# A change to a kernel

A Trainium2 kernel in raw Bass. Each change is traced through the code before it is run; then its result is given, and at the end why.

## The inputs

From the reference program:

~~~python
D_MODEL = 2048
BATCH = 1
SEQ = 256
DEPTH = 1
N_META = 16
CHUNK = 64
NORM_EPS = 1e-6
NEG_BIG = -1e30
F_FLOOR = 1e-12
BRANCH_WIDTH = 1024
N_BRANCH = 3
A_HEADS = 8
A_DK = 128
A_DV = BRANCH_WIDTH // A_HEADS
B_HEADS = 4
B_DQK = 128
B_DV = BRANCH_WIDTH // B_HEADS
B_CONV = 4
C_HEADS = 16
C_DH = BRANCH_WIDTH // C_HEADS
C_DECAY_RANK = 64
C_ICLR_RANK = 64
C_LN_EPS = 64e-5
SPLITS = (
    A_HEADS * A_DK, A_HEADS * A_DK, BRANCH_WIDTH, BRANCH_WIDTH,
    B_HEADS * B_DQK, B_HEADS * B_DQK, BRANCH_WIDTH, BRANCH_WIDTH,
    B_HEADS, B_HEADS, BRANCH_WIDTH,
    BRANCH_WIDTH, BRANCH_WIDTH, BRANCH_WIDTH, C_DECAY_RANK, C_ICLR_RANK,
    BRANCH_WIDTH,
    D_MODEL, D_MODEL, D_MODEL,
)
N_IN = sum(SPLITS)
C_SHIFT_WIDTH = 3 * BRANCH_WIDTH + C_DECAY_RANK + C_ICLR_RANK
_first_inputs = first_inputs
_narrow_inputs = first_inputs
DEPTH_2 = 2
D_MIX = 2 * D_MODEL
EPS = 1e-6
POOL_WIDTH = D_MIX // 4
POOL_WINDOWS = (2, 4, 8, 16)
POOL_GROUP = POOL_WIDTH // 4
def setup_inputs(seed=0):
    out = dict(first_inputs(seed))
    for name, value in second_inputs(seed + 1).items():
        if name != "x":
            out[name + "_2"] = value
    return out
def setup_inputs(seed=0):
    import zlib
    import numpy as np
    out = dict(_drawn_inputs(seed))
    spreads = {}
    factors = {'meta_tokens_2': 8.0,
     'pre_norm_w_2': 6.095,
     'post_norm_w_2': 8.0,
     'pool_scale_2': 8.0,
     'conv_b_2': 64.0,
     'dt_bias_2': 4.188,
     'a_log_2': 15.417,
     'd_skip_2': 64.0,
     'ssd_norm_w_2': 64.0}
    for name, (base, spread) in spreads.items():
        noise = np.random.default_rng([zlib.crc32(name.encode()), seed]).standard_normal(out[name].shape)
        drawn = base * np.exp(spread * noise) if base else spread * noise
        out[name] = jnp.asarray(drawn.astype(out[name].dtype))
    for name, factor in factors.items():
        out[name] = (out[name] * factor).astype(out[name].dtype)
    return out
~~~

## The kernel

This version passes the check below. Parts that the changes do not touch are left out, as marked.

~~~python
from contextlib import ExitStack
import numpy as np
import concourse.bass as bass
from concourse import mybir
ALU = mybir.AluOpType
ACT = mybir.ActivationFunctionType
F32 = mybir.dt.float32
U8 = mybir.dt.uint8
AX_X = mybir.AxisListType.X
P = 128
D = 2048
KT = D // P
SEQ, META = 256, 16
T = SEQ + META
TT = [(0, 128), (128, 128), (256, 16)]
# ... lines 16 to 70 left out
def vector_columns(stacks):
    at = {}
    for g, stack in enumerate(stacks):
# ... lines 74 to 81 left out
lb_in lb_exp tok_ready hg_exp hg_in hg_m ml_act ml_in ml_pe rk_act rk_in rk_pe rk_tok rk_free ups_in exp_in exp_used conv_in sq_in sq_done sq_sum meta2_in p2_in pw_in rope_in ssd_done act_pe score_ready score_masked top_ready keep_ready relu_ready relu_used b2_act b2_in b2_pe out_ready out_done
""".split()
def rope_tables():
    out = []
    for d in (128, 64):
        rot = d // 4
        half = rot // 2
        inv = np.power(np.float32(500000.0), -(np.arange(half, dtype=np.float32) * np.float32(2.0) / np.float32(rot)))
        ang = np.arange(T, dtype=np.float32)[None, :] * inv.astype(np.float32)[:, None]
        cos, sin = np.ones((d, T), np.float32), np.zeros((d, T), np.float32)
        cos[:half] = cos[half:rot] = np.cos(ang)
        sin[:half] = -np.sin(ang)
        sin[half:rot] = np.sin(ang)
# ... lines 95 to 97 left out
for _n, _stack in enumerate(PV2):
    _row = 0
    for _name, _rows in _stack:
        STACKS2.append((_name, _rows, _n * P, _row))
# ... lines 102 to 115 left out
def build(nc, ins, out):
# ... lines 117 to 119 left out
    with ctx:
# ... lines 121 to 157 left out
        work_full, work_free = S["work_full"], S["work_free"]
# ... lines 159 to 253 left out
        def section_act(act, n, dst, function=ACT.Copy, scale=1.0, first=0):
            t0 = tiles["act"].go(8 * n) - 8 * n
            with act.Fori(0, n) as i:
                for j in range(8):
                    act.wait_ge(proj_full, i * 8 + (t0 + j + 1))
                    act.activation(dst[:, bass.ds(i * 8 + j, 1), first:T], bank[j % 2][:, first:T].unsqueeze(1), function,
                                   scale=scale).then_inc(proj_free, 1)
# ... lines 261 to 267 left out
        def rms_root_act(act, first=0):
            row = sm[:, first:T]
            act.preload_act_table(ACT.Ln)
            act.activation(row, norm_bank(act)[:, first:T], ACT.Ln, bias=eps[:, 0:1]).then_inc(work_free, 1)
            act.drain()
            act.activation(row, row, ACT.Exp, scale=-0.5).then_inc(S["rms_rstd"], 1)
# ... lines 274 to 291 left out
        def gates_act(act, n):
            for _ in range(n):
# ... lines 294 to 297 left out
                act.activation(hT[:, t % KT, META:T], bank[t % 2][:, META:T], ACT.Exp, scale=-1.0).then_inc(proj_free, 1)
# ... lines 299 to 373 left out
        def hgrn_act(act):
# ... lines 375 to 377 left out
            act.activation(real(g[4]), real(q), ACT.Exp, scale=-1.0).then_inc(S["hg_exp"], 1)
            section_act(act, 1, f)
            act.drain()
            act.activation(flat(g[5]), flat(f), ACT.Exp, scale=-1.0).then_inc(S["hg_exp"], 1)
            section_act(act, 1, g[2])
            act.wait_ge(S["hg_in"], 1)
            act.activation(flat(g[4]), flat(f), ACT.Exp).then_inc(S["hg_exp"], 1)
# ... lines 385 to 387 left out
            act.activation(real(g[6]), real(g[3]), ACT.Exp, scale=-1.0).then_inc(S["hg_exp"], 1)
            gates_act(act, 2)
            act.wait_ge(S["stack_zero"], 3)
            for i, (t0, n) in enumerate(TT):
                for half in range(2):
                    u = turns["act"].go()
                    act.wait_ge(turn_full, u)
                    act.activation(tok3[0:n, i, 512 * half:512 * half + 512], tbank(u)[0:n, :], ACT.Copy)\
# ... lines 396 to 399 left out
            for n, m in enumerate(ENDS + [None]):
# ... lines 401 to 407 left out
                act.activation(me, se, ACT.Exp)
                act.activation(mo, po, ACT.Exp).then_inc(S["hg_exp"], 1)
# ... lines 410 to 423 left out
            for part in (slice(0, 2), slice(2, W8)):
                act.activation(real(g[2])[:, part], real(g[2])[:, part], ACT.Exp, scale=-0.5).then_inc(S["hg_exp"], 1)
# ... lines 426 to 434 left out
        def hgrn_pe(pe):
# ... lines 436 to 438 left out
            for i, (t0, n) in enumerate(TT):
                for half in range(2):
                    u = turns["pe"].go()
                    pe.wait_ge(turn_free, u)
                    for j in range(4):
                        mm = pe.transpose(tbank(u)[0:n, j * P:(j + 1) * P], g[2][:, 4 * half + j, t0:t0 + n], eye)
# ... lines 445 to 447 left out
            for n, m in enumerate([0] + ENDS + [None]):
# ... lines 449 to 485 left out
        def hgrn_dve(v):
# ... lines 487 to 490 left out
            v.tensor_tensor(lt, raw, raw, ALU.subtract).then_inc(S["lb_in"], 1)
# ... lines 492 to 496 left out
            v.tensor_tensor(lb, lt, lt, ALU.subtract)
# ... lines 498 to 546 left out
            for n, m in enumerate(ENDS + [None]):
# ... lines 548 to 584 left out
        def to_tokens_pe(pe, src):
            for i, (t0, n) in enumerate(TT):
                for half in range(2):
                    u = turns["pe"].go()
                    pe.wait_ge(turn_free, u)
                    for j in range(4):
                        mm = pe.transpose(tbank(u)[0:n, j * P:(j + 1) * P], src[:, 4 * half + j, t0:t0 + n], eye)
                    mm.then_inc(turn_full, 1)
        def to_tokens_act(act):
            for i, (t0, n) in enumerate(TT):
                for half in range(2):
                    u = turns["act"].go()
                    act.wait_ge(turn_full, u)
                    act.activation(tok3[0:n, i, 512 * half:512 * half + 512], tbank(u)[0:n, :], ACT.Copy)\
# ... lines 599 to 618 left out
        def mlstm_pe(pe):
# ... lines 620 to 629 left out
            for i, (t0, n) in enumerate(TT):
# ... lines 631 to 634 left out
            for h in range(B_HEADS):
# ... lines 636 to 642 left out
                for (at, t0), (_, n) in zip(E_AT, TT):
# ... lines 644 to 649 left out
                for out_tile in range(3):
                    u = work["pe"].go()
                    pe.wait_ge(work_free, u)
                    for i, (t0, n) in enumerate(TT):
# ... lines 654 to 665 left out
        def mlstm_act(act):
            c = ml["act"]
            section_act(act, 2, G[:, 0:2].rearrange("p a b t -> p (a b) t"))
            section_act(act, 1, g[2], ACT.Exp, -1.0, META)
            act.wait_ge(S["ml_in"], c["in"].go())
            act.activation(flat(g[4]), flat(g[5]), ACT.Exp, scale=-1.0).then_inc(S["ml_act"], 1)
# ... lines 672 to 676 left out
            act.activation(ROWS[:, TMP, :], ROWS[:, TMP, :], ACT.Exp, scale=-1.0)
            act.drain()
            act.activation(ROWS[:, TMP, :], ROWS[:, TMP, :], ACT.Ln, bias=1.0).then_inc(S["ml_act"], 1)
            act.activation(real(g[6]), real(g[3]), ACT.Exp, scale=-1.0).then_inc(S["ml_act"], 1)
# ... lines 681 to 683 left out
            for h in range(B_HEADS):
                act.wait_ge(S["ml_in"], c["in"].go())
                sc = mlsc[h % 2]
                act.activation(sc[:, 0:416], sc[:, 0:416], ACT.Exp, scale=-1.0)
                act.activation(sc[0:16, 416:E_END], sc[0:16, 416:E_END], ACT.Exp, scale=-1.0)
                act.activation(mlm[h % 2], mlm[h % 2], ACT.Exp, scale=-1.0)
# ... lines 690 to 699 left out
            act.activation(g[0][:, 0:4], g[0][:, 0:4], ACT.Exp, scale=-0.5).then_inc(S["ml_act"], 1)
            gates_act(act, 1)
        def mlstm_dve(v):
# ... lines 703 to 733 left out
            v.tensor_tensor(ROWS[:, LF, :], ROWS[:, LF, :], ROWS[:, TMP, :], ALU.subtract)
# ... lines 735 to 737 left out
            v.tensor_tensor(ROWS[:, IG, :], ROWS[:, IG, :], ROWS[:, B_, :], ALU.subtract)
# ... lines 739 to 752 left out
            for h in range(B_HEADS):
# ... lines 754 to 756 left out
                for i, (t0_, n) in enumerate(TT):
                    at = E_AT[i][0]
                    ins_ = v.tensor_scalar(sc[0:n, at:at + T - t0_], wbank(u)[0:n, t0_:T], gcol[0:n, i, h:h + 1], 0.0,
                                           ALU.subtract, ALU.max)
# ... lines 761 to 772 left out
                for (at, _), (_, n) in zip(E_AT, TT):
# ... lines 774 to 861 left out
        def rwkv_up_pe(pe):
            pe.wait_ge(S["ups_in"], 32)
            pe.wait_ge(S["rk_act"], rk["pe"]["act"].go())
            for j in range(W8):
                for part in (0, 64):
                    u = work["pe"].go()
                    pe.wait_ge(work_free, u)
                    pe.matmul(wbank(u)[:, 0:T], ups[part:part + 64, j * P:(j + 1) * P], wa[part:part + 64, :],
# ... lines 870 to 882 left out
        def rwkv_pe(pe):
# ... lines 884 to 917 left out
            for n, (x, src) in enumerate(((1, g[6]), (0, g[5]), (2, g[6]))):
# ... lines 919 to 926 left out
            for n, x in enumerate((1, 2)):
# ... lines 928 to 960 left out
            for i, (m, q) in enumerate(STEPS):
# ... lines 962 to 1026 left out
        def rwkv_act(act):
            def wait():
                act.wait_ge(S["rk_in"], rk["act"]["in"].go())
            def fn(dst, src, f, scale=1.0):
                act.activation(dst, src, f, scale=scale).then_inc(S["rk_act"], 1)
# ... lines 1032 to 1037 left out
            fn(flat(g[4]), flat(g[4]), ACT.Exp, -1.0)
            fn(flat(g[5]), flat(g[5]), ACT.Exp, -1.0)
# ... lines 1040 to 1043 left out
            fn(flat(g[4]), flat(g[4]), ACT.Exp)
# ... lines 1045 to 1048 left out
            fn(flat(g[4]), flat(tmp8), ACT.Exp)
            wait()
            fn(flat(g[4]), flat(tmp8), ACT.Exp, -1.0)
            wait()
            for j in range(W8):
                act.wait_ge(proj_full, tiles["act"].go())
                act.activation(g[3][:, j, META:T], bank[j % 2][:, META:T], ACT.Copy)
                act.activation(wk[:, j, META:T], bank[j % 2][:, META:T], ACT.Exp, scale=-1.0).then_inc(proj_free, 1)
# ... lines 1057 to 1068 left out
            for q in range(4):
                for n, dst in enumerate((k_tok, b_tok)):
# ... lines 1071 to 1090 left out
            fn(real(g[6]), real(g[6]), ACT.Exp, -0.5)
            gates(FILL[4])
        def rwkv_dve(v):
# ... lines 1094 to 1099 left out
            def to(name):
                v.drain()
                v.nop().then_inc(S[name], 1)
            t0 = tiles["dve"].go(34) - 34
            def shift(src, tmp, mu):
                v.tensor_tensor(tmp[:, :, 1:T], src[:, :, 0:T - 1], src[:, :, 1:T], ALU.subtract)
# ... lines 1106 to 1113 left out
            v.tensor_tensor(sh[:, 1:T], wa[:, 0:T - 1], wa[:, 1:T], ALU.subtract)
# ... lines 1115 to 1118 left out
            for j in range(W8):
                for dst, bias in ((g[4], "rwkv_w0"), (g[5], "rwkv_a0")):
                    v.tensor_scalar(dst[:, j, :], full()[:, 0:T], vec(bias, 1, j), None, ALU.add).then_inc(work_free, 1)
# ... lines 1122 to 1133 left out
            v.tensor_tensor(flat(g[4]), flat(tmp8), flat(g[4]), ALU.subtract)
# ... lines 1135 to 1160 left out
            for n, at in enumerate((META - 1, span(0).stop - 1, span(1).stop - 1, span(2).stop - 1)):
# ... lines 1162 to 1172 left out
            for x, src in enumerate((g[6], g[5], g[1], g[2])):
# ... lines 1174 to 1225 left out
            for i, (m, q) in enumerate(STEPS):
# ... lines 1227 to 1276 left out
        def block_end_pe(pe):
# ... lines 1278 to 1282 left out
            for name in ("meta", "own", "both"):
                pe.wait_ge(work_free, work["pe"].go())
                banks[name] = wbank(work["pe"].n)
                if name == "meta":
                    norm_uses.append(work["pe"].n)
# ... lines 1288 to 1331 left out
        def block_end_act(act):
# ... lines 1333 to 1336 left out
            for t in range(KT):
                act.wait_ge(proj_full, tiles["act"].go())
                act.activation(squares1[:, t, META:T], bank[t % 2][:, META:T], ACT.Square, scale=SQ).then_inc(S["rms_sq"], 1)
                act.activation(hT[:, t, META:T], bank[t % 2][:, META:T], ACT.Copy).then_inc(proj_free, 1)
                if t == 4:
                    b = turned()[:, 0:KT * META].rearrange("p (k t) -> p k t", t=META)
                    act.activation(squares1[:, :, 0:META], b, ACT.Square, scale=SQ).then_inc(S["meta_sq"], 1)
# ... lines 1344 to 1347 left out
                if t == 8:
                    row = sm[:, 0:META]
                    act.activation(row, norm_bank(act)[:, 0:META], ACT.Ln, bias=eps[:, 0:1]).then_inc(work_free, 1)
                    act.drain()
                    act.activation(row, row, ACT.Exp, scale=-0.5).then_inc(S["rms_rstd"], 1)
                if t == 5:
                    act.wait_ge(S["rows_in"], 1)
                if t >= 5:
                    act.drain()
                    for k in range(raw.n, min(raw.n + 2, t + 1)):
                        raw.go()
                        act.activation(xnT[:, k, META:T], hT[:, k, META:T], ACT.Copy, scale=gpre[:, k:k + 1])\
# ... lines 1360 to 1364 left out
            act.activation(n_row[:, META:T], n_row[:, META:T], ACT.Ln, bias=eps[:, 0:1]).then_inc(S["rms_rstd"], 1)
            act.drain()
            act.activation(sm[:, META:T], l_row[:, META:T], ACT.Exp, scale=-0.5)
            act.wait_ge(S["rows_in"], 4)
            act.activation(c_row[:, META:T], c_row[:, META:T], ACT.Exp, scale=-0.5).then_inc(S["rms_rstd"], 1)
# ... lines 1370 to 1417 left out
            v.wait_ge(S["rms_rstd"], rstd.go())
            raw_tiles_dve(v, c, META)
            v.drain()
            for k in range(KT):
                v.scalar_tensor_tensor(hT[:, k, META:T], hT[:, k, META:T], gf[:, k:k + 1], r1, ALU.mult, ALU.mult)
            v.drain()
        LAYERS = 2
        w2_rows = ins["w_in_2"].rearrange("l (k p) n -> p (l k) n", p=P)
        w2_out = ins["w_out_2"].rearrange("l (k p) n -> p (l k) n", p=P)
        mix = [merged[:, k] for k in range(8)] + [G[:, 4 + k // 8, k % 8] for k in range(16)] + \
              [G[:, 2, k] for k in range(8)]
        SUB = 2 * KT - W8
        PVC2 = vector_columns(PV2)
        y_pool, rest = merged[:, 0:8], merged[:, 8:16]
        pool_w = flat(wk)[:, 0:2048].rearrange("p (k n) -> p k n", n=256)
        rows = rest[0:32]
        DT, ZZ, TM, DA = 0, 1, 2, 3
        cs_two = sb("cs", [P, 3, T])
        cs = cs_two[0:32]
        SSD_AT = [0, 272, 416]
        L_END = 432
        PARTS = [(0, 16), (16, 144), (144, T)]
        COLS = [(0, 0), (0, 1), (0, 2), (1, 1), (1, 2), (2, 2)]
        cols2 = sm[:, 0:288].rearrange("p (a h) -> p a h", h=32)
        bias2, alog2 = sm[0:32, 320:321], sm[0:32, 321:322]
        skips = sm[:, 322:354]
        dskip = sm[:, 354:370]
        cb = flat(wk)[:, 0:L_END]
        decay = [flat(wk)[:, L_END * (1 + i):L_END * (2 + i)] for i in range(2)]
        tables = fc[:, FC["blk"][0]:FC["blk"][0] + 4 * T]
        cosA, sinA, cosI, sinI = (tables[:, T * i:T * (i + 1)] for i in range(4))
        partner, *steps_at = (flat(wk)[:, 3 * L_END + T * i:3 * L_END + T * (i + 1)] for i in range(3))
        means = G[:, 2:4].rearrange("p a (b c) t -> p (a b) c t", c=4)[:, :, 0, :]
        exps = tok[:, 0:W8 * T].rearrange("p (a t) -> p a t", t=T)
        keep = flat(wk)[:, 0:3 * T].rearrange("p (i t) -> p i t", i=3)
        scratch = [flat(wk)[:, (3 + i) * T:(4 + i) * T] for i in range(5)]
        wcol = sm[:, 0:48].rearrange("p (i h) -> p i h", h=16)
        top8, srow, nmax = sm[:, 48:56], sm[:, 56:60], sm[:, 60:64]
        TQ = [(0, 16), (16, 128), (144, 128)]
        PT_AT = [0, 400, 272]
        PT_END = 656
        SCORED = [3, 6, 8, 11, 14, 16]
        vtok = tok[:, 0:768].rearrange("p (i c) -> p i c", i=3)
        probs = [tok[:, 768 + T * i:768 + T * (i + 1)] for i in range(3)]
        probsT = [tok[:, 1600 + PT_END * i:1600 + PT_END * (i + 1)] for i in range(2)]
        q_, iq_, kv_ = g[1], g[0], g[6]
        attn, a_gate = g[2], rest
        kv_k, kv_i, iw_row = kv_[:, 0:2], kv_[:, 4:5], cs_two[32:48, 1, :]
        ROPE_TILES = [(q_, j, "A") for j in range(8)] + [(iq_, j, "I") for j in range(8)] + \
                     [(kv_k, 0, "A"), (kv_k, 1, "A"), (kv_i, 0, "I")]
        EARLY = 2
        squares = G[:, 0:2].rearrange("p a b t -> p (a b) t")
        out_sb = [flat(G[:, 2 + i])[:, 0:D] for i in range(2)]
        LAST = LAYERS - 1
        gpost = sm[:, 354:370]
        out_banks = []
        def begin(layer):
# ... lines 1475 to 1480 stand in the diff
                    last_use[s] = (proj_full, tiles["sp"].now(2 * s + 2 - 8))
                def cols(c, n):
                    return w2_rows[:, bass.ds(layer * KT, KT), c:c + n]
                def section(c0, n):
                    t0 = tiles["sp"].go(8 * n) - 8 * n
                    for s in range(SLOTS):
                        slot_load(sp, s, cols(c0 + s * BLK, BLK))
                    if n > 1:
                        with sp.Fori(0, n - 1) as i:
                            for s in range(SLOTS):
                                sp.wait_ge(proj_full, i * 8 + (t0 + 2 * s + 2))
                                sp.dma_start(ring[:, s], w2_rows[:, bass.ds(layer * KT, KT),
                                                                 bass.ds(i * (SLOTS * BLK) + (c0 + (SLOTS + s) * BLK), BLK)])\
                                  .then_inc(w_loaded[s], 16)
                    for s in range(SLOTS):
                        last_use[s] = (proj_full, t0 + (8 * (n - 1) + 2 * s + 2))
                section(0, 2)
                section(2048, 2)
                sp.wait_ge(*last_use[1])
                for at, c0, n in ((0, DT2_COL, 32), (32, IK2_COL + 64, 16)):
                    sp.dma_start(ring[:, 1, :, at:at + n], cols(c0, n)).then_inc(w_loaded[1], 16)
                last_use[1] = (proj_full, tiles["sp"].go(2))
                section(4096, 3)
                section(Q2_COL, 1)
                section(AG2_COL + 1024, 1)
                section(AG2_COL, 1)
                for s in range(2):
                    slot_load(sp, s, cols(K2_COL + s * BLK, BLK))
                    last_use[s] = (proj_full, tiles["sp"].go(2))
                sp.wait_ge(*last_use[2])
                for at in (0, 64):
                    sp.dma_start(ring[:, 2, :, at:at + 64], cols(IK2_COL, 64)).then_inc(w_loaded[2], 16)
                last_use[2] = (proj_full, tiles["sp"].go(2))
                t0 = tiles["sp"].go(16) - 16
                for c in range(2):
                    for half in range(2):
                        n = KT if half == 0 else SUB - KT
                        slot_load(sp, 2 * c + half, w2_out[:, bass.ds(layer * (2 * KT) + half * KT, n),
                                                           c * BLK:(c + 1) * BLK], k=n)
                with sp.Fori(0, NM - 1) as i:
                    for c in range(2):
                        sp.wait_ge(proj_full, i * 4 + (t0 + 2 * c + 2))
                        for half in range(2):
                            n = KT if half == 0 else SUB - KT
                            sp.dma_start(ring[:, 2 * c + half, 0:n],
                                         w2_out[:, bass.ds(layer * (2 * KT) + half * KT, n),
                                                bass.ds(i * (2 * BLK) + (2 + c) * BLK, BLK)])\
                              .then_inc(w_loaded[2 * c + half], 16)
                for s in range(SLOTS):
                    last_use[s] = (proj_full, t0 + (12 + 2 * (s // 2) + 2))
                for s in range(SLOTS):
                    sp.wait_ge(*last_use[s])
                    sp.dma_start(wide[:, s], w2_out[:, bass.ds(layer * (2 * KT) + SUB, W8), 2 * BLK * s:2 * BLK * (s + 1)])\
                      .then_inc(w_loaded[s], 16)
                tiles["sp"].go(16)
        def layers_pool(pool):
            pool.dma_start(meta2, ins["meta_tokens_2"]).then_inc(S["meta2_in"], 16)
            pool.dma_start(tables, ins["rope"]).then_inc(S["rope_in"], 16)
            for layer in range(LAYERS):
# ... lines 1540 to 1550 left out
                for gr in range(4):
                    group = G[:, 2 + gr // 2, 4 * (gr % 2):4 * (gr % 2) + 4, m0:T]
# ... lines 1553 to 1559 left out
                for i, (t0, n) in enumerate(TQ):
# ... lines 1561 to 1569 left out
        def layers_pe(pe):
# ... lines 1571 to 1576 left out
            def wait(name, k=1):
                pe.wait_ge(S[name], count["pe"][name].go(k))
# ... lines 1579 to 1597 left out
            for layer in range(LAYERS):
                m0 = begin(layer)
                if layer:
                    b = use()
                    norm_uses.append(work["pe"].n)
# ... lines 1603 to 1627 left out
                for i, (t0, n) in enumerate(TT):
                    pe.transpose(b[0:n, 32 * i:32 * (i + 1)], rows[:, DT, t0:t0 + n], eye[0:32, 0:32])
                for a, (i, part) in enumerate(COLS):
                    t0, n = TT[i]
                    mm = pe.transpose(b[0:n, 32 * (3 + a):32 * (4 + a)], cs[:, part, t0:t0 + n], eye[0:32, 0:32])
                mm.then_inc(work_full, 1)
                def group_sums(gr):
                    b = use()
                    wait("sq_sum")
                    pe.matmul(b[:, m0:T], ones, G[:, 2 + gr // 2, 4 * (gr % 2), m0:T], start=True, stop=True).then_inc(work_full, 1)
                for half in range(2):
                    for i, (t0, n) in enumerate(TT):
                        for q in range(2):
                            b = turn()
                            for jj in range(4):
                                mm = pe.transpose(b[0:n, jj * P:(jj + 1) * P], g[4 + half][:, 4 * q + jj, t0:t0 + n], eye)
                            mm.then_inc(turn_full, 1)
                    for gr in range(2 * half, 2 * half + 2):
                        b = use()
                        for at, (t0, n) in zip(SSD_AT, TT):
                            mm = pe.matmul(b[0:n, at:at + T - t0], g[6][:, gr, t0:t0 + n],
                                           g[6][:, 4 + gr, t0:T], start=True, stop=True)
                        mm.then_inc(work_full, 1)
                        for pair in range(4):
                            n = (4 * gr + pair) % 8
# ... lines 1653 to 1655 left out
                            if gr and pair == 0:
                                group_sums(gr - 1)
                            b = use()
                            wait("b2_pe", 3 if n == 0 else 2)
                            for i, (at, (t0, _)) in enumerate(zip(SSD_AT, TT)):
                                for hh in range(2):
                                    x0 = 64 * ((8 * gr + 2 * pair + hh) % 16)
                                    s0 = max(t0, m0)
                                    mm = pe.matmul(b[64 * hh:64 * hh + 64, s0:T], tok3[:, i, x0:x0 + 64],
                                                   decay[hh][:, at + s0 - t0:at + T - t0], start=(i == 0), stop=(i == 2))
# ... lines 1666 to 1695 left out
                for i, (t0, n) in enumerate(TQ[1:]):
                    mm = pe.transpose(b[:, 16 * i:16 * i + 16], iw_row[:, t0:t0 + n], eye[32:48, 32:48])
                mm.then_inc(work_full, 1)
                for i, (t0, n) in enumerate(TQ):
# ... lines 1700 to 1705 left out
                for t0, n in TQ[1:]:
                    for pair in range(8):
                        first, second = turn(), turn()
                        for po, b in ((0, first), (64, second)):
                            pe.matmul(b[:, 0:t0 + n], iq_[po:po + 64, pair, t0:t0 + n], kv_[po:po + 64, 4, 0:t0 + n],
# ... lines 1711 to 1713 left out
                for h in range(8):
# ... lines 1715 to 1735 left out
                    for s, (s0, n) in enumerate(TQ):
# ... lines 1737 to 1759 left out
                norm_uses.append(work["pe"].n)
# ... lines 1761 to 1789 left out
        def layers_act(act):
            def wait(name, k=1):
                act.wait_ge(S[name], count["act"][name].go(k))
# ... lines 1793 to 1800 left out
                        act.activation(dst[:, bass.ds(i * 8 + j, 1), first:T], bank[j % 2][:, first:T].unsqueeze(1), ACT.Copy)\
                           .then_inc(proj_free, 1)
            def tile(dst, m, first=0):
                act.wait_ge(proj_full, tiles["act"].go())
                act.activation(dst[:, first:T], bank[(tiles["act"].n - 1) % 2][0:m, first:T], ACT.Copy)\
                   .then_inc(proj_free, 1)
            def turned():
                act.wait_ge(turn_full, turns["act"].go())
                return tbank(turns["act"].n)
            for layer in range(LAYERS):
                m0 = begin(layer)
                if layer:
                    pre = vec2("pre_norm_w_2", 16)
                    for k in range(KT):
                        wait("h_tile")
                        act.activation(squares[:, k, :], hT[:, k, :], ACT.Square, scale=SQ).then_inc(S["rms_sq"], 1)
                        act.activation(xnT[:, k, :], hT[:, k, :], ACT.Copy, scale=pre[:, k:k + 1]).then_inc(S["raw_in"], 1)
                    rms_root_act(act)
                tiles["act"].go(2)
                wait("seam_out")
                for j in range(2, W8):
                    tile(g[0][:, j, :], P)
                def exp_slot():
                    n = count["act"]["exp_used"].go() - 1
                    if n >= W8:
                        act.wait_ge(S["exp_used"], n - W8 + 1)
                    return exps[:, n % W8, :]
                def gate_tile(dst):
                    act.wait_ge(proj_full, tiles["act"].go())
                    b = bank[(tiles["act"].n - 1) % 2][:, m0:T]
                    act.activation(dst[:, m0:T], b, ACT.Copy)
                    act.activation(exp_slot()[:, m0:T], b, ACT.Exp, scale=-1.0).then_inc(proj_free, 1)
                def conv_exp(t):
                    wait("conv_in")
                    act.activation(exp_slot(), wk[:, t % W8, :], ACT.Exp, scale=-1.0).then_inc(S["exp_in"], 1)
                for j in range(3 * W8):
                    gate_tile(G[:, 1 + j // W8, j % W8, :])
                wait("b2_in")
                act.wait_ge(proj_full, tiles["act"].go(2))
                act.activation(rows[:, DT, :], bank[0][0:32, 0:T], ACT.Copy)
                act.activation(iw_row, bank[0][32:48, 0:T], ACT.Copy).then_inc(proj_free, 2)
                for t in range(3 * W8):
                    tile(G[:, 4 + t // W8, t % W8, :], P)
                    if t:
                        conv_exp(t - 1)
                    if t == 2:
                        wait("b2_in")
                        act.activation(rows[:, ZZ, :], rows[:, ZZ, :], ACT.Exp)
                        act.activation(alog2, alog2, ACT.Exp)
                        done()
                for j in range(W8):
                    tile(q_[:, j, :], P, m0)
                    if j == 0:
                        conv_exp(3 * W8 - 1)
                for half in range(2):
                    for i, (t0, n) in enumerate(TT):
                        for q in range(2):
                            b = turned()
# ... lines 1859 to 1868 stand in the diff
                        act.activation(G[:, 2 + half, pair, m0:T], G[:, 4 + half, pair, m0:T], ACT.Square).then_inc(S["sq_done"], 1)
                tile(kv_[:, 0, :], P)
                wait("b2_in")
                r4 = means[:, :, m0:T]
                act.activation(r4, r4, ACT.Ln)
                act.drain()
                act.activation(r4, r4, ACT.Exp, scale=-0.5)
                done()
                for j in range(1, 4):
                    tile(kv_[:, j, :], P)
                act.wait_ge(proj_full, tiles["act"].go(2))
                act.activation(kv_[:, 4, :], bank[0][:, 0:T], ACT.Copy).then_inc(proj_free, 2)
                tile(xnT[:, 0, :], P, m0)
                for i, (t0, n) in enumerate(TQ):
                    b = turned()
                    act.activation(vtok[0:n, i, :], b[0:n, 0:256], ACT.Copy).then_inc(turn_free, 1)
                k = EARLY - 1
                tile(xnT[:, k, :], P, m0)
                for i, (t0, n) in enumerate(TQ[1:]):
                    for h in range(16):
                        b = turned()
                        if h >= 2:
                            wait("relu_used")
                        act.activation(scratch[1 + h % 2][:, 0:t0 + n], b[:, 0:t0 + n], ACT.Relu).then_inc(turn_free, 1)
                        done("relu_ready")
                        if h % 2 == 1 and 8 * i + h // 2 + 1 in SCORED:
                            k += 1
                            tile(xnT[:, k, :], P, m0)
                    wait("relu_used", 2)
                act.activation(g[3][:, :, m0:T], a_gate[:, :, m0:T], ACT.Exp, scale=-1.0).then_inc(S["b2_act"], 1)
                queries = [i for i in range(3) if TQ[i][0] >= m0]
                for h in range(8):
                    for i in queries:
                        t0, n = TQ[i]
                        wait("b2_in")
                        p = probs[i][0:n, 0:t0 + n]
                        act.activation(p, p, ACT.Exp, bias=nmax[0:n, i:i + 1], scale=P ** -0.5,
                                       accum_out=srow[0:n, i:i + 1])
                        done()
                    b = turned()
                    d = probsT[h % 2]
                    act.activation(d[0:16, m0:T], b[0:16, m0:T], ACT.Copy)
                    act.activation(d[:, 272:400], b[:, 272:400], ACT.Copy).then_inc(turn_free, 1)
                    b = turned()
                    act.activation(d[:, 400:PT_END], b[:, 0:256], ACT.Copy).then_inc(turn_free, 1)
                    done("act_pe")
                    k += 1
                    tile(xnT[:, k, :], P, m0)
                tiles["act"].go(16)
                for k in range(KT):
                    wait("b2_in")
                    act.activation(squares[:, k, m0:T], xnT[:, k, m0:T], ACT.Square, scale=SQ).then_inc(S["rms_sq"], 1)
                    if k == 12 and layer != LAST:
                        b = turned()
                        act.activation(pv[:], b[:, 0:2 * P], ACT.Copy).then_inc(turn_free, 1)
                rms_root_act(act, m0)
            for q in range(4):
                for i in range(2 if q < 3 else 1):
# ... lines 1927 to 1929 left out
        def layers_dve(v):
            def wait(name, k=1):
                v.wait_ge(S[name], count["dve"][name].go(k))
# ... lines 1933 to 1935 left out
            def to(name):
                v.drain()
                v.nop().then_inc(S[name], 1)
# ... lines 1939 to 1947 left out
            for layer in range(LAYERS):
# ... lines 1949 to 1956 left out
                for half in range(2):
                    v.tensor_copy(dskip[64 * half:64 * half + 64, :],
                                  skips[64 * half:64 * half + 64, :].rearrange("p (a two) -> p a two", two=2)[:, :, half])
                v.drain()
                for j in range(W8):
# ... lines 1962 to 1964 left out
                    if j % 2 == 0:
                        continue
                    i, w = j // 2, 2 << (j // 2)
                    s2, y2, x2 = rest[:, 2 * i:2 * i + 2], y_pool[:, 2 * i:2 * i + 2], g[0][:, 2 * i:2 * i + 2]
                    v.tensor_tensor(y2[:, :, w:T], s2[:, :, w:T], s2[:, :, 0:T - w], ALU.subtract)
# ... lines 1970 to 1972 left out
                    v.scalar_tensor_tensor(y2[:, :, w:T], y2[:, :, w:T], 1.0 / w, x2[:, :, w:T], ALU.mult, ALU.subtract)
                    v.tensor_tensor(y2[:, :, 0:w], y2[:, :, 0:w], x2[:, :, 0:w], ALU.subtract)
                to("b2_pe")
                v.nop().then_inc(S["b2_in"], 1)
# ... lines 1977 to 1991 left out
                to("b2_in")
# ... lines 1993 to 1999 left out
                def steps():
# ... lines 2001 to 2016 left out
                    v.scalar_tensor_tensor(row(DA), row(DA), 1.0, row(ZZ), ALU.add, ALU.mult)
                    v.tensor_scalar(row(DT), row(DT), 0.0, None, ALU.max)
                    v.drain()
                    v.scalar_tensor_tensor(row(DT), row(DA), 2.0, row(DT), ALU.mult, ALU.add)
                    v.drain()
                    v.tensor_scalar(row(DA), row(DT), alog2, -1.0, ALU.mult, ALU.mult)
                    v.drain()
                    for t0, t1 in PARTS:
                        v.tensor_tensor_scan(cs[:, 0, t0:t1], ones_row[0:32].to_broadcast([32, t1 - t0]),
                                             rows[:, DA, t0:t1], 0.0, ALU.mult, ALU.add)
                    v.drain()
                    for q in range(1, 4):
                        v.tensor_copy(cs_two[32 * q:32 * q + 32, 0, :], cs[:, 0, :])
                    v.tensor_copy(cs[:, 1, 16:T], cs[:, 0, 16:T])
                    v.tensor_copy(cs[:, 2, 144:T], cs[:, 0, 144:T])
                    v.tensor_scalar(cs[:, 1, 0:16], cs[:, 0, 0:16], cs[:, 0, 15:16], None, ALU.subtract)
                    v.drain()
                    v.tensor_scalar(cs[:, 2, 0:144], cs[:, 1, 0:144], cs[:, 0, 143:144], None, ALU.subtract)
                    v.drain()
                cw, cbias = PVC2["conv_w_2"], PVC2["conv_b_2"]
                def conv(t):
                    in_g(1)
                    src, dst = G[:, 4 + t // W8, t % W8, :], wk[:, t % W8, :]
                    v.tensor_scalar(dst, src, pv[:, cw + 72 + t:cw + 73 + t], pv[:, cbias + t:cbias + t + 1], ALU.mult, ALU.add)
                    for d in range(1, 4):
                        v.drain()
                        at = cw + 24 * (3 - d) + t
                        v.scalar_tensor_tensor(dst[:, d:T], src[:, 0:T - d], pv[:, at:at + 1], dst[:, d:T], ALU.mult, ALU.add)
                    to("conv_in")
                def conv_silu(t):
                    wait("exp_in")
                    slot = exps[:, (count["dve"]["exp_used"].go() - 1) % W8, :]
                    v.tensor_scalar(slot, slot, 1.0, None, ALU.add)
                    v.drain()
                    v.reciprocal(slot, slot)
                    v.drain()
                    v.tensor_tensor(G[:, 4 + t // W8, t % W8, :], wk[:, t % W8, :], slot, ALU.mult).then_inc(S["exp_used"], 1)
                for t in range(3 * W8):
                    conv(t)
                    if t:
                        conv_silu(t - 1)
                    if t == W8:
                        steps()
                conv_silu(3 * W8 - 1)
                in_g(W8)
                v.drain()
                def rope(n):
                    dst, j, kind = ROPE_TILES[n]
                    r0 = 0 if dst is kv_k or dst is kv_i else m0
                    live, half, cos, sin = (slice(0, 32), 16, cosA, sinA) if kind == "A" else (slice(0, 96), 8, cosI, sinI)
                    t, d = partner[live, r0:T], dst[live, j, r0:T]
                    v.stream_shuffle(t, d, [r ^ half if r < 2 * half else r for r in range(32)])
                    v.drain()
                    v.tensor_tensor(t, t, sin[live, r0:T], ALU.mult)
                    v.tensor_tensor(d, d, cos[live, r0:T], ALU.mult)
                    v.drain()
                    v.tensor_tensor(d, d, t, ALU.add)
                    v.drain()
# ... lines 2075 to 2081 stand in the diff
                for d in decay:
                    v.memset(d[:, 416:L_END], 0.0)
                v.drain()
# ... lines 2085 to 2091 stand in the diff
                v.tensor_copy(cols2[0:16, 8, :], bb[0:16, 8, :])
# ... lines 2093 to 2098 stand in the diff
                        xt = tok3[0:n, i, :].rearrange("p (h d) -> p h d", d=64)
                        v.tensor_tensor(xt, xt, cols2[0:n, i, 16 * half:16 * half + 16].unsqueeze(2).to_broadcast([n, 16, 64]),
                                        ALU.mult)
                    to("b2_pe")
                    for gr in range(2 * half, 2 * half + 2):
                        b = full()
                        v.tensor_copy(cb[0:16, 416:L_END], b[0:16, 416:L_END])
                        v.tensor_copy(cb[:, 0:416], b[:, 0:416]).then_inc(work_free, 1)
                        v.drain()
                        for at, (t0, n) in zip(SSD_AT, TT):
                            v.tensor_tensor(cb[0:n, at:at + n], cb[0:n, at:at + n], causal[0:n, 0:n], ALU.mult)
# ... lines 2110 to 2131 stand in the diff
                            y = G[:, 4 + j // 8, j % 8, m0:T]
                            v.scalar_tensor_tensor(y, y, dskip[:, j:j + 1], full()[:, m0:T], ALU.mult, ALU.add)\
                             .then_inc(work_free, 1)
                            v.drain()
                            v.tensor_tensor(y, y, G[:, 2 + j // 8, j % 8, m0:T], ALU.mult)
                            to("sq_in")
# ... lines 2138 to 2145 stand in the diff
                wait("b2_act")
                for k in range(KT):
                    y = G[:, 4 + k // 8, k % 8, m0:T]
                    v.scalar_tensor_tensor(y, y, vec2("ssd_norm_w_2", 1, k), means[:, k // 4, m0:T], ALU.mult, ALU.mult)\
                     .then_inc(S["ssd_done"], 1)
                v.drain()
                in_g(6)
                for n in range(16, len(ROPE_TILES)):
                    rope(n)
                v.tensor_scalar(wcol[:, 1:3, :], full()[:, 0:32].rearrange("p (i h) -> p i h", i=2), IDX_SCALE, None,
                                ALU.mult).then_inc(work_free, 1)
                to("b2_pe")
                v.memset(keep[0:16, 0, 0:16], 0.0)
                to("top_ready")
                for i, (t0, n) in enumerate(TQ):
                    if i == 0:
                        continue
                    acc, work_row = scratch[0][:, 0:t0 + n], scratch[3][:, 0:t0 + n]
                    for h in range(16):
                        wait("relu_ready")
                        r = scratch[1 + h % 2][:, 0:t0 + n]
                        if h == 0:
                            v.tensor_scalar(acc, r, wcol[:, i, 0:1], None, ALU.mult)
                        else:
                            v.scalar_tensor_tensor(acc, r, wcol[:, i, h:h + 1], acc, ALU.mult, ALU.add)
                        to("relu_used")
                    v.nop().then_inc(S["score_ready"], 1)
                    wait("score_masked")
                    src = acc
                    for r in range(TOPK // 8):
                        v.max(top8, src)
                        v.drain()
                        v.match_replace(work_row, top8, src, -3e38)
                        v.drain()
                        src = work_row
                    v.tensor_scalar(keep[:, i, 0:t0 + n], work_row, -2e38, -1e30, ALU.is_gt, ALU.mult)
                    to("top_ready")
                wait("keep_ready", 3)
                wait("b2_act")
                queries = [i for i in range(3) if TQ[i][0] >= m0]
                for h in range(8):
                    for i in queries:
                        t0, n = TQ[i]
                        p = probs[i][0:n, 0:t0 + n]
                        v.tensor_tensor(p, full()[0:n, 0:t0 + n], keep[0:n, i, 0:t0 + n], ALU.add).then_inc(work_free, 1)
                        v.drain()
                        v.reduce_max(nmax[0:n, i:i + 1], p, AX_X)
                        v.drain()
                        v.tensor_scalar(nmax[0:n, i:i + 1], nmax[0:n, i:i + 1], -float(P) ** -0.5, None, ALU.mult)
                        to("b2_in")
                    for i in queries:
                        t0, n = TQ[i]
                        wait("b2_act")
                        v.reciprocal(srow[0:n, i:i + 1], srow[0:n, i:i + 1])
                        v.drain()
                        p = probs[i][0:n, 0:t0 + n]
                        v.tensor_scalar(p, p, srow[0:n, i:i + 1], None, ALU.mult)
                    to("b2_pe")
# ... lines 2204 to 2212 left out
                for k in range(KT):
                    v.wait_ge(proj_full, tiles["dve"].go())
                    v.tensor_tensor(xnT[:, k, m0:T], xnT[:, k, m0:T], bank[k % 2][:, m0:T], ALU.add).then_inc(proj_free, 1)
                    to("b2_in")
# ... lines 2217 to 2280 left out
        def _(pool):
# ... lines 2282 to 2285 left out
            for n, stack in enumerate(PV1):
# ... lines 2287 to 2292 left out
            for j, name in enumerate(("mlstm_ig_b", "mlstm_fg_b")):
# ... lines 2294 to 2352 left out
        def _(act):
# ... lines 2354 to 2362 left out
            act.activation(junk[0:META, 0:D], m_tok, ACT.Square, scale=SQ, accum_out=ssq[0:META, 3:4]).then_inc(S["x_sq"], 1)
            act.wait_ge(S["x0_in"], 16)
            act.drain()
            act.activation(junk[:, 0:D], x_tok[0], ACT.Square, scale=SQ, accum_out=ssq[:, 0:1]).then_inc(S["x_sq"], 1)
            act.wait_ge(S["x1_in"], 16)
            act.drain()
            act.activation(junk[:, 0:D // 2], x_tok[1][:, 0:D // 2], ACT.Square, scale=SQ, accum_out=ssq[:, 1:2])\
# ... lines 2370 to 2372 left out
            act.activation(ssq[:, 0:2], ssq[:, 0:2], ACT.Ln, bias=eps[:, 0:1])
            act.activation(ssq[0:META, 3:4], ssq[0:META, 3:4], ACT.Ln, bias=eps[0:META, 0:1])
            act.drain()
            act.activation(rstd3[:, 0:2], ssq[:, 0:2], ACT.Exp, scale=-0.5)
            act.activation(rstd3[0:META, 2:3], ssq[0:META, 3:4], ACT.Exp, scale=-0.5).then_inc(S["x_rstd"], 1)
# ... lines 2378 to 2380 left out
            act.activation(sm[:, 296:304], sm[:, 296:304], ACT.Exp).then_inc(S["lb_exp"], 1)
# ... lines 2382 to 2450 left out
~~~

## The check

Each version is built for the chip and then run in the instruction-level simulator with its race detector on. The run must end, and the outputs must be finite and agree with the reference within bounds. A version can fail by a data race, a semaphore race, a deadlock, NaN or inf, wrong values, a read of memory that it has not written, or a refusal by the build. The simulator fills memory that was never written with NaN and refuses most reads of bytes that still belong to an earlier tile.

## Change 1, to the kernel above

~~~diff
--- before.py
+++ after.py
@@ -1475,6 +1475,14 @@
             return META if layer == LAST else 0
         def vec2(name, n, at=0):
             return pv[:, PVC2[name] + at:PVC2[name] + at + n]
+        def decay_pieces(m0):
+            out = []
+            for a, (i, part) in enumerate(COLS):
+                t0, n = TT[i]
+                p0, p1 = max(t0, m0, PARTS[part][0]), PARTS[part][1]
+                if p1 > p0:
+                    out.append((a, n, SSD_AT[i] + p0 - t0, p0, p1))
+            return out
         def layers_load(sp):
             for layer in range(LAYERS):
                 for s in range(SLOTS):
@@ -1859,10 +1867,15 @@
                             act.activation(tok3[0:n, i, 512 * q:512 * q + 512], b[0:n, :], ACT.Copy).then_inc(turn_free, 1)
                     done()
                     for pair in range(8):
-                        for d in decay:
-                            wait("b2_in")
-                            act.activation(d[:, m0:416], d[:, m0:416], ACT.Exp)
-                            act.activation(d[0:16, 416:L_END], d[0:16, 416:L_END], ACT.Exp)
+                        wait("b2_in")
+                        for hh, d in enumerate(decay):
+                            h = 16 * half + 2 * pair + hh
+                            for a, n, at, p0, p1 in decay_pieces(m0):
+                                act.activation(d[0:n, at:at + p1 - p0], steps_at[hh][0:n, p0:p1], ACT.Relu,
+                                               bias=cols2[0:n, 3 + a, h:h + 1], scale=-1.0)
+                            act.drain()
+                            act.activation(d[:, m0:416], d[:, m0:416], ACT.Exp, scale=-1.0)
+                            act.activation(d[0:16, 416:L_END], d[0:16, 416:L_END], ACT.Exp, scale=-1.0)
                             done()
                         tile((iq_, a_gate)[half][:, pair, :], P, m0)
                         wait("sq_in")
@@ -2075,7 +2088,7 @@
                 def spread_steps(j):
                     for hh in range(2):
                         v.stream_shuffle(steps_at[hh][:, m0:T], cs_two[:, 0, m0:T], [2 * j + hh] * 32)
-                    v.drain()
+                    to("b2_in")
                 def group_mean(gr):
                     v.tensor_scalar(means[:, gr, m0:T], full()[:, m0:T], 1.0 / 512, EPS, ALU.mult, ALU.add).then_inc(work_free, 1)
                 v.memset(tok3[:, 2, :], 0.0)
@@ -2085,7 +2098,6 @@
                 v.nop().then_inc(S["b2_pe"], 1)
                 if layer == 0:
                     wait("rope_in", 16)
-                spread_steps(0)
                 b = full()
                 bb = b[:, 0:288].rearrange("p (a h) -> p a h", h=32)
                 v.tensor_copy(cols2[0:16, 2, :], bb[0:16, 2, :])
@@ -2093,6 +2105,7 @@
                 v.tensor_copy(cols2[:, 0:2, :], bb[:, 0:2, :])
                 v.tensor_copy(cols2[:, 3:8, :], bb[:, 3:8, :]).then_inc(work_free, 1)
                 v.drain()
+                spread_steps(0)
                 for half in range(2):
                     wait("b2_act")
                     for i, (t0, n) in enumerate(TT):
@@ -2110,22 +2123,13 @@
                         v.drain()
                         for pair in range(4):
                             for hh in range(2):
-                                h, d, b = 8 * gr + 2 * pair + hh, decay[hh], steps_at[hh]
-                                for a, (i, part) in enumerate(COLS):
-                                    t0, n = TT[i]
-                                    p0, p1 = max(t0, m0, PARTS[part][0]), PARTS[part][1]
-                                    if p1 <= p0:
-                                        continue
-                                    at = SSD_AT[i] + p0 - t0
-                                    v.tensor_scalar(d[0:n, at:at + p1 - p0], b[0:n, p0:p1],
-                                                    cols2[0:n, 3 + a, h:h + 1], 0.0, ALU.subtract, ALU.min)
-                                to("b2_in")
-                            for hh in range(2):
                                 d = decay[hh]
                                 wait("b2_act")
                                 v.tensor_tensor(d[0:16, 416:L_END], d[0:16, 416:L_END], cb[0:16, 416:L_END], ALU.mult)
                                 v.tensor_tensor(d[:, m0:416], d[:, m0:416], cb[:, m0:416], ALU.mult)
                                 to("b2_pe")
+                            if 4 * gr + pair + 1 < 16:
+                                spread_steps(4 * gr + pair + 1)
                             if gr and pair == 0:
                                 group_mean(gr - 1)
                             j = 4 * gr + pair
@@ -2138,8 +2142,6 @@
                             if j >= 8:
                                 in_g(1)
                             rope(j)
-                            if j + 1 < 16:
-                                spread_steps(j + 1)
                 in_g(8)
                 group_mean(3)
                 to("b2_in")
~~~

### Trace

1. The hunks, in order.
 - Hunk 1 adds `decay_pieces(m0)`, which lists `(a, n, at, p0, p1)` from `COLS`, `TT`, `PARTS` and `SSD_AT`.
 - Hunk 2 (ACT): one `wait("b2_in")` per pair instead of two. Each head gets Relu writes into `decay[hh]` from `steps_at[hh]` and `cols2`, a drain, two Exp with `scale=-1.0`, and `done()`.
 - Hunk 3 (DVE): `spread_steps` ends with `to("b2_in")` instead of a drain.
 - Hunks 4 and 5: `spread_steps(0)` moves from before the `cols2` copies to after their drain.
 - Hunk 6: the DVE subtract/min and its two `to("b2_in")` go. `spread_steps(4 * gr + pair + 1)` now follows the two products.
 - Hunk 7: the old spread after `rope(j)` goes.

2. Names and shapes of `decay_pieces`. It stands beside `vec2`, in the scope that holds `COLS`, `PARTS` and `SSD_AT`, all assigned before the engine functions run.
 For `m0 = 0`: a=0 gives columns 0:16, a=1 16:144, a=2 144:272. For a=3, t0=128, so p0=128, p1=144, at=272, columns 272:288. For a=4, at = 272+144-128 = 288, to 416. For a=5, t0=256, n=16, at=416, to 432.
 For `m0 = 16`, a=0 has p1=p0 and is skipped, and the rest start at 16. The Exp reads `d[:, m0:416]` and `d[0:16, 416:L_END]`, all of it written, with 128 rows for i=0,1 and 16 rows for i=2. No unwritten byte is read.

3. Arithmetic. The removed lines made min(steps - col, 0). ACT computes func(scale*in + bias), so Relu gives max(col - steps, 0), the exact negative, with one rounding. Exp with scale -1 restores the sign. Above the diagonal both forms give exp(0)=1, and `cb` is masked by `causal`.
 Is the head index equal? Old: 8*gr + 2*pair + hh with pair 0..3. New: 16*half + 2*pair + hh with pair 0..7. For gr=3, pair 2, hh 1: 24+4+1=29. For half=1, pair=6: 16+12+1=29. Equal; the last is 31 in both.
 Does a large cumulative sum matter? A finite huge difference gives exp to 0 in either form. Only an infinite sum would differ, and with `a_log_2` scaled by 15.417 that would need its undrawn size to exceed about 5.7; the distribution is not printed. Such a sum would also endanger the scan differences already in use.

4. Operand legality. The bias `cols2[0:n, 3 + a, h:h + 1]` is an [n,1] SBUF pointer starting at partition 0, like `nmax[0:n, i:i + 1]`. Input and output are SBUF views of `wk`. The Trainium skill says that cheap functions such as relu are in every activation table set, so alternating Relu and Exp reads no function missing from the loaded set.

5. Who writes `cols2` before ACT reads it? Indices 3:8 come from `v.tensor_copy(cols2[:, 3:8, :], bb[:, 3:8, :])`, and index 8 (a=5, 16 rows) from `cols2[0:16, 8, :]`. Then come `v.drain()`, `spread_steps(0)` and its `to("b2_in")`. At its old place the increment would have come before the copies; at its new place it covers them. The read is ordered.

6. Count of `b2_in`. The DVE gives one from `spread_steps(0)` and one for 4*gr+pair+1 = 1..15, so 16. ACT waits once per pair over 2*8 = 16 pairs. The following `to("b2_in")` after `group_mean(3)` is matched by ACT's wait before the Ln. Before the pairs, the printed DVE increments are the nop after the pools and one `to`; the printed ACT waits are the one before the DT copy and the one at t == 2. Removed and kept numbers agree, and the printed producer is one engine in order.
 `b2_act`: `done()` still runs twice a pair, and the DVE still waits twice. `b2_pe` still gets two a pair, plus one per half, matching `3 if n == 0 else 2`.

7. Does the earlier increment for pair j+1 let ACT overwrite `decay` while PE still reads it for pair j? `spread_steps(j+1)` precedes the DVE's `full()` for pair j, so `b2_in` alone does not protect the matmul operand. At j=0, PE may still be multiplying when `b2_in` has reached pair 1's value.
 ACT, however, after pair 0's second `done()` runs the tile, then `wait("sq_in")`, then Square, and only then reaches pair 1's Relu. The DVE's `to("sq_in")` follows `v.scalar_tensor_tensor(y, y, dskip[:, j:j + 1], full()[:, m0:T], ...)`, which waits for PE's sums of pair 0. So matmul, `full()`, `sq_in`, Relu is a chain. It holds likewise at j=7 into half 1, with the token copies in between. The line carrying PE's increment is left out, but the same `full()` already depended on it before the DVE's own overwrite.

8. `decay` against the DVE's products. The DVE multiplies `d` in place after `wait("b2_act")`. ACT's next write to that `d` follows `sq_in`, after the drains in `to("b2_pe")`. While the DVE multiplies `decay[0]`, ACT works on `decay[1]`, a separate 432-column range.

9. `steps_at` written by spread j+1 while ACT reads spread j. The DVE reaches the spread only after both `wait("b2_act")` in the hh loop. ACT's second `done()` follows the Relu on `steps_at[1]`, the drain and the Exp. The body of `done` is left out; the Relu is in any case behind the explicit `act.drain()`, so the overwrite cannot meet it. At j=15 nothing is spread. `rope` touches `partner`, columns 1296:1568, while `steps_at` starts at 1568.

10. ACT's own read after write: Relu to Exp over the same bytes. `act.drain()` stands between, once per head. Exp to DVE passes `done()`, whose use is unchanged. On the DVE, the shuffle's source `cs_two` was drained inside `steps()`, and no later DVE instruction reads `steps_at`, so dropping the separate drain costs nothing; `to` itself drains.

11. First use in a layer. The memset of `d[:, 416:L_END]` is drained before `spread_steps(0)`, so ACT's Relu on rows 0:16 follows it. The `wk` columns were last used by conv, whose DVE products end with `conv_silu(3 * W8 - 1)` and a drain, before the same increment. After the loop, `wcol` overwrites sm 16:48, apart from the bias columns of `cols2` at sm 96:288; after the `b2_act` waits the last bias reads are finished in any case. `scratch` and `keep` over `decay` come after `full()` of pair 15.

12. Cycles. For pair j, ACT needs `b2_in(j)`, given during pair j-1 before its `full()`. The DVE needs `b2_act`, PE needs `b2_pe`, then `full()`, then `sq_in`. At half 1 the DVE waits for the token `done()`, which ACT reaches after `sq_in(7)`, already given. `group_sums(gr - 1)` needs squares of earlier pairs only. No wait depends on a later event.

13. Weighing. No certain fault is found. The riskiest new access is ACT's Relu into `decay` for pair j+1 after an early `b2_in`; it is closed by `wait("sq_in")` behind the DVE's `full()`. The `cols2` bias is closed by the moved `spread_steps(0)`. What remains is unseen lines and overflow in the scan. The forecast is a pass.

Verdict before the run: it passes the check (chance of passing: 90 in 100).

### Result

The version passed the check. It also gave the right result on a Trainium2 chip.

## Why change 1 passed

A near version produced NaN or inf:

~~~text
NonfiniteError: dt.float32@wk_set+1568:[[2176, 128], [1, 16]]_acted has 1799 nonfinite elements, 87.841796875%
~~~

From that version to this one:

~~~diff
--- before.py
+++ after.py
@@ -1872,6 +1872,9 @@
                             h = 16 * half + 2 * pair + hh
                             for a, n, at, p0, p1 in decay_pieces(m0):
-                                act.activation(d[0:n, at:at + p1 - p0], steps_at[hh][0:n, p0:p1], ACT.Exp,
-                                               bias=cols2[0:n, 3 + a, h:h + 1])
+                                act.activation(d[0:n, at:at + p1 - p0], steps_at[hh][0:n, p0:p1], ACT.Relu,
+                                               bias=cols2[0:n, 3 + a, h:h + 1], scale=-1.0)
+                            act.drain()
+                            act.activation(d[:, m0:416], d[:, m0:416], ACT.Exp, scale=-1.0)
+                            act.activation(d[0:16, 416:L_END], d[0:16, 416:L_END], ACT.Exp, scale=-1.0)
                             done()
                         tile((iq_, a_gate)[half][:, pair, :], P, m0)
@@ -2099,7 +2102,7 @@
                 bb = b[:, 0:288].rearrange("p (a h) -> p a h", h=32)
                 v.tensor_copy(cols2[0:16, 2, :], bb[0:16, 2, :])
-                v.tensor_scalar(cols2[0:16, 8, :], bb[0:16, 8, :], -1.0, None, ALU.mult)
+                v.tensor_copy(cols2[0:16, 8, :], bb[0:16, 8, :])
                 v.tensor_copy(cols2[:, 0:2, :], bb[:, 0:2, :])
-                v.tensor_scalar(cols2[:, 3:8, :], bb[:, 3:8, :], -1.0, None, ALU.mult).then_inc(work_free, 1)
+                v.tensor_copy(cols2[:, 3:8, :], bb[:, 3:8, :]).then_inc(work_free, 1)
                 v.drain()
                 spread_steps(0)
@@ -2123,7 +2126,6 @@
                                 d = decay[hh]
                                 wait("b2_act")
-                                v.scalar_tensor_tensor(d[0:16, 416:L_END], d[0:16, 416:L_END], 1.0, cb[0:16, 416:L_END],
-                                                       ALU.min, ALU.mult)
-                                v.scalar_tensor_tensor(d[:, m0:416], d[:, m0:416], 1.0, cb[:, m0:416], ALU.min, ALU.mult)
+                                v.tensor_tensor(d[0:16, 416:L_END], d[0:16, 416:L_END], cb[0:16, 416:L_END], ALU.mult)
+                                v.tensor_tensor(d[:, m0:416], d[:, m0:416], cb[:, m0:416], ALU.mult)
                                 to("b2_pe")
                             if 4 * gr + pair + 1 < 16:
~~~

The easiest place to break was the upper limit on the exponent. Entries whose source token follows the target are removed only later, by `causal` through `cb`, so their raw `steps - col` can be large and positive. The passing code limits it first: `ACT.Relu` with `bias=cols2[...]` and `scale=-1.0` gives max(col - steps, 0), and after `act.drain()` `ACT.Exp` with `scale=-1.0` gives at most 1.

The near version ran `ACT.Exp` directly on `steps_at[hh]` with the negated column as bias and limited the result only afterwards, with `ALU.min` against 1.0 on the DVE. The message names `wk_set+1568`, stride 2176, 128 by 16, `_acted`. Offset 1568 is 3*432 + 272, so the operand is `steps_at[0]`, columns 0:16, all 128 rows: piece a=0 of a layer with `m0 = 0`. Of 2048 results 1799 were nonfinite, 87.84 %. Rows 16:128 of that piece, 1792 entries, lie wholly after their targets; likely most of the count is there, since the message gives no positions.

The deciding rule comes from the message: a nonfinite activation result fails the run at once, even if a later `min` would remove it. Whether the near version would give right values on a chip was not run.

The trace in hindsight. The forecast was right. Step 3 decided it: Relu yields the exact negative of the old clamped difference, so the exponent never exceeds 0. One statement there is false: "Above the diagonal both forms give exp(0)=1". The scan restarts at each entry of `PARTS`, so for source 16 and target 15 the two sums come from separate scans and the difference may have either sign; the value is then anywhere from 0 to 1. Both forms still agree and `causal` masks it. The other numbers recount correctly: 16 `b2_in` increments against 16 waits, head 29, columns 288:416, `partner` 1296:1568. Steps 6 and 9 leaned on the unprinted body of `done`, and step 7 on PE's unprinted increment. The pass settles these for the simulator, and step 3's overflow doubt for the checked inputs.

To carry over. When a clamp before an exponential is moved or fused, check that every entry is still limited before the Exp runs, including entries that a later mask or `min` would discard, because the checker tests the activation's own result.
